# A change to a kernel

A Trainium2 kernel in raw Bass. Each change is traced through the code before it is run; then its result is given, and at the end why.

## The inputs

From the reference program:

~~~python
D_MODEL = 1024
BATCH = 1
SEQ = 1024
DEPTH = 1
N_MIXERS = 2
N_LAYERS_A = (DEPTH + N_MIXERS - 1) // N_MIXERS
N_LAYERS_B = DEPTH // N_MIXERS
N_META = 16
D_RNN = D_MODEL
N_LRU_BLOCKS = 4
LRU_BLOCK = D_RNN // N_LRU_BLOCKS
CONV_WIDTH = 4
LRU_C = 8.0
HEAD_DIM = 64
N_Q_HEADS = D_MODEL // HEAD_DIM
N_KV_HEADS = 4
Q_PER_KV = N_Q_HEADS // N_KV_HEADS
WINDOW = 128
QKV_WIDTH = (N_Q_HEADS + 2 * N_KV_HEADS) * HEAD_DIM
N_BUCKETS = 32
MAX_EXACT = N_BUCKETS // 2
MAX_DISTANCE = WINDOW
N_EXPERTS = 64
TOP_K = 8
N_GROUPS = 8
TOPK_GROUPS = 4
D_EXPERT = 256
D_SHARED = 256
ROUTED_SCALE = 2.5
EXPERT_BLOCK = 256
ALPHA = (2 * DEPTH) ** 0.25
BETA = (8 * DEPTH) ** -0.25
LN_EPS = 1e-5
kernel_name = "hybrid_rglru_swa_sink_moe_deepnorm"
_drawn_inputs = setup_inputs
def setup_inputs(seed: int = 0) -> dict:
    key = jax.random.key(seed)
    ks = jax.random.split(key, 24)
    f32 = jnp.float32
    nrm = lambda k, s, sc: jax.random.normal(k, s, f32) * sc
    u = jax.random.uniform(ks[8], (N_LAYERS_A, D_RNN), f32, minval=0.9, maxval=0.999)
    s8 = u ** (1.0 / LRU_C)
    a_param = jnp.log(s8) - jnp.log1p(-s8)
    return {
        "x": nrm(ks[0], (BATCH, SEQ, D_MODEL), 1.0),
        "meta_tokens": nrm(ks[1], (N_META, D_MODEL), 1.0),
        "rg_w_in": nrm(ks[2], (N_LAYERS_A, D_MODEL, 2 * D_RNN), D_MODEL ** -0.5),
        "rg_b_in": nrm(ks[3], (N_LAYERS_A, 2 * D_RNN), 0.01),
        "rg_conv_w": nrm(ks[4], (N_LAYERS_A, CONV_WIDTH, D_RNN), CONV_WIDTH ** -0.5),
        "rg_conv_b": nrm(ks[5], (N_LAYERS_A, D_RNN), 0.01),
        "rg_w_gates": nrm(ks[6], (N_LAYERS_A, N_LRU_BLOCKS, LRU_BLOCK, 2 * LRU_BLOCK), LRU_BLOCK ** -0.5),
        "rg_b_gates": nrm(ks[7], (N_LAYERS_A, N_LRU_BLOCKS, 2 * LRU_BLOCK), 0.01),
        "rg_a_param": a_param,
        "rg_w_out": nrm(ks[9], (N_LAYERS_A, D_RNN, D_MODEL), D_RNN ** -0.5 * BETA),
        "attn_w_qkv": nrm(ks[10], (N_LAYERS_B, D_MODEL, QKV_WIDTH), D_MODEL ** -0.5),
        "attn_sinks": nrm(ks[11], (N_LAYERS_B, N_Q_HEADS), 1.0),
        "attn_w_o": nrm(ks[12], (N_LAYERS_B, N_Q_HEADS * HEAD_DIM, D_MODEL), (N_Q_HEADS * HEAD_DIM) ** -0.5 * BETA),
        "rel_bias_table": nrm(ks[13], (N_BUCKETS, N_Q_HEADS), 0.5),
        "ln_gain": 1.0 + nrm(ks[14], (DEPTH, 2, D_MODEL), 0.02),
        "ln_bias": nrm(ks[15], (DEPTH, 2, D_MODEL), 0.02),
        "router_w": nrm(ks[16], (DEPTH, D_MODEL, N_EXPERTS), D_MODEL ** -0.5),
        "router_bias": nrm(ks[17], (DEPTH, N_EXPERTS), 0.01),
        "expert_w_gu": nrm(ks[18], (DEPTH, N_EXPERTS, D_MODEL, 2 * D_EXPERT), D_MODEL ** -0.5),
        "expert_w_down": nrm(ks[19], (DEPTH, N_EXPERTS, D_EXPERT, D_MODEL), D_EXPERT ** -0.5 * BETA),
        "shared_w_gu": nrm(ks[20], (DEPTH, D_MODEL, 2 * D_SHARED), D_MODEL ** -0.5),
        "shared_w_down": nrm(ks[21], (DEPTH, D_SHARED, D_MODEL), D_SHARED ** -0.5 * BETA),
    }
def setup_inputs(seed=0):
    import zlib
    import numpy as np
    out = dict(_drawn_inputs(seed))
    spreads = {}
    factors = {'rg_b_gates': 16.76}
    for name, (base, spread) in spreads.items():
        noise = np.random.default_rng([zlib.crc32(name.encode()), seed]).standard_normal(out[name].shape)
        drawn = base * np.exp(spread * noise) if base else spread * noise
        out[name] = __import__('jax').numpy.asarray(drawn.astype(out[name].dtype))
    for name, factor in factors.items():
        out[name] = (out[name] * factor).astype(out[name].dtype)
    return out
~~~

## The kernel

This version passes the check below. Parts that the changes do not touch are left out, as marked.

~~~python
import math
import concourse.bass as bass
import numpy as np
from concourse import mybir
from concourse.alu_op_type import AluOpType as ALU
ACT = mybir.ActivationFunctionType
AX = mybir.AxisListType.X
F32 = mybir.dt.float32
F32R = mybir.dt.float32r
BF16 = mybir.dt.bfloat16
I32 = mybir.dt.int32
U32 = mybir.dt.uint32
P = 128
D = 1024
KT = D // P
N_META = 16
SEQ = 1024
L = N_META + SEQ
CHUNK = 348
LP = 3 * CHUNK
TILES = -(-L // P)
ROWS = [min(P, L - i * P) for i in range(TILES)]
# ... lines 23 to 28 left out
TOP_K = 8
GROUPS = 8
GSIZE = E // GROUPS
TOP_GROUPS = 4
F = 256
FT = F // P
ROUTED_SCALE = 2.5
ALPHA = 2.0 ** 0.25
LN_EPS = 1e-5
BIG = 3e38
BLOCK = 164
REST = BLOCK - P
NB_MAX = -(-L // BLOCK)
STRIDE = NB_MAX * BLOCK
# ... lines 43 to 56 stand in the diff
class SbufMap:
    def __init__(self, nc):
        self.nc = nc
        self.base = -(-nc.sbuf_base // 64) * 64
    def at(self, name, offset, shape, dtype):
        return self.nc.alloc_sbuf_tensor_at(name, list(shape), dtype, offset=self.base + offset)
class Chain:
    def __init__(self, eng, sem):
        self.eng, self.sem, self.n = eng, sem, 0
    def step(self, ins):
        self.n += 1
        ins.then_inc(self.sem, 1)
        self.eng.wait_ge(self.sem, self.n)
def split_product(pe, out, lhs, rhs, first, last):
    pe.matmul(out, lhs[0], rhs[0], start=first, stop=False)
    pe.matmul(out, lhs[0], rhs[1], start=False, stop=False)
    return pe.matmul(out, lhs[1], rhs[0], start=False, stop=last)
def build(nc, hT, h_rows, w_in, chan, w_gates, w_out, ln, router_w, router_b, w_gu, w_down,
          sh_gu, sh_down, out):
# ... lines 76 to 84 stand in the diff
    tri = m.at("tri", o + 512, [P, P], BF16)
    ones = m.at("ones", o + 768, [P, P], BF16)
    iota_e_i = m.at("iota_e_i", o + 1024, [P, E], I32)
    iota_e = m.at("iota_e", o + 1280, [P, E], F32)
    list_start_i = m.at("list_start_i", o + 1536, [P, E], I32)
    list_start = m.at("list_start", o + 1792, [P, E], F32)
# ... lines 91 to 97 stand in the diff
    lru_coef = m.at("lru_coef", o + 5376, [P, 2, KT], F32)
    sp_tmp = m.at("sp_tmp", o + 5440, [P, 4, KT], F32)
    stats = m.at("stats", o + 5568, [P, 2, 6], F32)
    mv = m.at("mv", o + 5632, [P, 2], F32)
# ... lines 102 to 110 stand in the diff
    NW = 3
    win_raw = [m.at(f"win_raw{j}", 66816 + 8192 * j, [P, KT, P], F32) for j in range(NW)]
# ... lines 113 to 126 left out
    pads = m.at("pads", 191488, [P, LIST_COLS, 2], I32)
# ... lines 128 to 146 left out
    h1 = m.at("h1", 166432, [P, TILES, D], F32)
# ... lines 148 to 156 left out
    wd_raw = [m.at(f"wd_raw{j}", 74240 + 16384 * j, [P, FT, D], F32) for j in range(2)]
    wd_lo = [m.at(f"wd_lo{j}", 74240 + 16384 * j, [P, FT, D], F32R) for j in range(2)]
    wd_hi = [m.at(f"wd_hi{j}", 74240 + 16384 * j + 8192, [P, FT, D], F32R) for j in range(2)]
    xg = [m.at(f"xg{j}", 107008 + 8192 * j, [P, 2, D], F32) for j in range(2)]
    ysb = [m.at(f"ysb{j}", 8192 * j, [P, 2, D], F32) for j in range(2)]
    xT = m.at("xT", 16384, [P, KT, 2, BLOCK], F32R)
    gact = m.at("gact", 27136, [P, FT, BLOCK], F32)
    hid = m.at("hid", 28480, [P, FT, BLOCK], F32)
    up_lo = m.at("up_lo", 29824, [P, STEPS, BLOCK], F32)
# ... lines 166 to 178 stand in the diff
    win_loaded = [sem(f"win_loaded{j}") for j in range(NW)]
    win_hi_ready, win_lo_ready = sem("win_hi_ready"), sem("win_lo_ready")
# ... lines 181 to 193 left out
    pool_step = sem("pool_step")
    wout_loaded = sem("wout_loaded")
    wout_hi_ready, wout_lo_ready = sem("wout_hi_ready"), sem("wout_lo_ready")
    dve_steps, pool_n = [], [0]
# ... lines 198 to 201 left out
    with nc.Block() as block:
        @block.sync
        def _(sp):
# ... lines 205 to 219 left out
            for k in range(KT):
                sp.dma_start(hT_raw[:, k, 0:L], hT[k * P:(k + 1) * P, :]).then_inc(hT_loaded[k], 16)
                if k == 0:
                    sp.dma_start(par[:, :], chan).then_inc(par_loaded, 16)
            load_win(1)
# ... lines 225 to 232 stand in the diff
                    load_wg(q // (2 * LT))
            sp.wait_ge(tile_done, PER * (LRU_BLOCKS - 1) + 2 * LT)
# ... lines 235 to 237 left out
        def _(pool):
            s = Chain(pool, pool_step)
            s.step(pool.memset(hT_raw[:, :, L:LP], 0.0))
            s.step(pool.memset(xr[:, :, 0:CONV - 1], 0.0))
            s.step(pool.memset(ident[:, :], 0.0))
            s.step(pool.affine_select(out=ident[:, :], in_=ident[:, :], compare_op=ALU.not_equal,
                                      fill=1.0, base=0, pattern=[[-1, P]], channel_multiplier=1))
            s.step(pool.memset(ones[:, :], 1.0))
            s.step(pool.affine_select(out=tri[:, :], in_=ones[:, :], compare_op=ALU.is_gt,
                                      fill=0.0, base=0, pattern=[[1, P]], channel_multiplier=-1))
            s.step(pool.iota(iota_e_i[:, :], pattern=[[1, E]], base=0, channel_multiplier=0))
            s.step(pool.iota(list_start_i[:, :], pattern=[[STRIDE, E]], base=0,
                             channel_multiplier=0))
            s.step(pool.iota(block_id_i[:, :], pattern=[[1, 1]], base=0, channel_multiplier=1))
            s.step(pool.tensor_copy(iota_e[:, :], iota_e_i[:, :]))
# ... lines 253 to 267 stand in the diff
                pool.tensor_tensor(win_lo[q % NW][:, :, :], win_raw[q % NW][:, :, :],
                                   win_hi[q % NW][:, :, :].bitcast(F32), ALU.subtract
# ... lines 270 to 314 left out
        def _(act):
# ... lines 316 to 333 left out
            act.wait_ge(pool_step, 1)
            for k in range(KT):
                act.wait_ge(hT_loaded[k], 16)
                act.activation(hT_hi[:, k, :], hT_raw[:, k, :], ACT.Copy).then_inc(hT_hi_ready, 1)
# ... lines 338 to 344 left out
            act.wait_ge(pool_step, 2)
            for n in range(LRU_BLOCKS):
# ... lines 347 to 350 left out
                act.activation(wg_hi[:, :, :], wg_raw[:, :, :], ACT.Copy).then_inc(wg_hi_ready, 1)
                for j in range(2 * LT):
# ... lines 353 to 355 left out
                    if j < LT:
                        if n:
                            act.wait_ge(conv_done, LT * (n - 1) + j + 1)
                        act.activation(rows3(xr[:, j, CONV - 1:]), src, ACT.Identity,
                                       bias=par[:, C_BIN + KT + ch:C_BIN + KT + ch + 1]
                                       ).then_inc(tile_read, 1)
                    else:
                        act.activation(rows3(zT[:, ch, :]), src, ACT.Gelu_apprx_tanh,
                                       bias=par[:, C_BIN + ch:C_BIN + ch + 1]
# ... lines 365 to 369 left out
                for j in range(2 * LT, PER):
# ... lines 371 to 374 left out
                    act.activation(rows3(to[:, c, :]), src, ACT.Sigmoid, bias=par[:, b:b + 1]
                                   ).then_inc(tile_read, 1)
                act.wait_ge(tile_read, s + PER)
# ... lines 378 to 383 stand in the diff
                                   scale=lru_coef[:, 0, ch:ch + 1])
                    act.activation(th[:, c, :], gate_a[:, c, :], ACT.Tanh,
                                   scale=lru_coef[:, 1, ch:ch + 1]).then_inc(th_ready, 1)
# ... lines 387 to 393 left out
        def _(dve):
            s = Chain(dve, dve_step)
            dve.wait_ge(pool_step, 1)
            for k in range(KT):
# ... lines 398 to 409 stand in the diff
            dve.wait_ge(par_loaded, 16)
            s.step(dve.tensor_scalar(r, e, 2.0, None, ALU.add))
            s.step(dve.reciprocal(r, r))
            s.step(dve.tensor_tensor(r, e, r, ALU.mult))
            s.step(dve.tensor_tensor(q2, r, r, ALU.mult))
            s.step(dve.tensor_scalar(v, q2, 1.0 / 19, 1.0 / 17, ALU.mult, ALU.add))
            for d in (15, 13, 11, 9, 7, 5, 3, 1):
                s.step(dve.tensor_tensor(v, v, q2, ALU.mult))
                s.step(dve.tensor_scalar(v, v, 1.0 / d, None, ALU.add))
            s.step(dve.scalar_tensor_tensor(v, v, 2.0, r, ALU.mult, ALU.mult))
# ... lines 420 to 422 left out
            dve.tensor_scalar(lru_coef[:, 1, :], v, LRU_C, None, ALU.mult).then_inc(coef_ready, 1)
            for n in range(LRU_BLOCKS):
# ... lines 425 to 437 left out
                for c in range(LT):
# ... lines 439 to 441 left out
                    dve.scalar_tensor_tensor(th[:, c, :], gate_a[:, c, :], 1.0, th[:, c, :],
                                             ALU.add, ALU.mult).then_inc(mult2_ready, 1)
# ... lines 444 to 465 left out
    place_ready, listed = sem("place_ready"), sem("listed")
    pool_steps = pool_n[0]
    cols = lambda i: slice(i * P, i * P + ROWS[i])
# ... lines 469 to 471 left out
                                               sem("sched_loaded"))
# ... lines 473 to 486 stand in the diff
    wgu_hi_ready, wgu_lo_ready = sem("wgu_hi_ready"), sem("wgu_lo_ready")
# ... lines 488 to 493 left out
    def of_block(eng, t, what, top):
        return eng.value_load(sched_row[0:1, bass.ds(t * 4 + what, 1)], min_val=0, max_val=top)
    with nc.Block() as block:
        @block.sync
        def _(sp):
# ... lines 499 to 502 left out
            sp.dma_start(rbias[:, :], router_b.to_broadcast([P, E])).then_inc(b_loaded, 16)
# ... lines 504 to 516 left out
            sp.dma_start(h1_rows[cols(i), :], h1[0:ROWS[i], i, :]).then_inc(h1_stored, 16)
# ... lines 518 to 523 left out
            sp.wait_ge(listed, 16 * TILES * TOP_K)
            n = blocks_to_run(sp)
            with sp.Fori(0, n + 2, 2) as i:
# ... lines 527 to 538 stand in the diff
                    sp.dma_start(wgu_raw[b][:, :, :],
                                 w_gu[bass.ds(e, 1)].rearrange("o (k p) c -> p (o k) c", p=P)
# ... lines 541 to 543 left out
                    sp.dma_start(wd_raw[b][:, :, :],
                                 w_down[bass.ds(e, 1)].rearrange("o (k p) c -> p (o k) c", p=P)
                                 ).then_inc(wd_loaded[b], 16)
        @block.gpsimd
        def _(pool):
            s = Chain(pool, pool_step)
            s.n = pool_steps
            pool.memset(h1T[:, :, L:LP], 0.0).then_inc(z_clear, 1)
            pool.wait_ge(list_cleared, 16)
            def enlist(i):
                r = ROWS[i]
# ... lines 555 to 563 stand in the diff
                    pool.wait_ge(b_loaded, 48)
                s.step(pool.tensor_tensor(h1[0:r, i, :], h1[0:r, i, :], ln_b[0:r, 0, :], ALU.mult))
                pool.tensor_tensor(h1[0:r, i, :], h1[0:r, i, :], ln_b[0:r, 1, :], ALU.add
                                   ).then_inc(norm_ready, 1)
                if i >= 3:
                    enlist(i - 3)
# ... lines 570 to 595 stand in the diff
            fetch(1, 1, 0)
            pool.wait_ge(gathered[0], 32)
            keep_rows(0)
            with pool.Fori(0, n, 2) as i:
                for b in range(2):
                    t = i + b
                    pool.wait_ge(wd_hi_ready, t * FT + FT)
# ... lines 603 to 607 left out
                    pool.wait_ge(y_stored[1 - b], i * 16 + 16 + 16 * b)
                    pool.sem_inc(ysb_free, 1)
# ... lines 610 to 625 stand in the diff
                if i >= 2:
# ... lines 627 to 629 left out
                for k in range(KT):
# ... lines 631 to 633 left out
                    for n in range(2):
                        mm = split_product(pe, bank[:, 2 * (i % 2) + n, :],
# ... lines 636 to 639 left out
            def turn(i):
                r = ROWS[i]
                pe.wait_ge(norm_ready, i + 1)
                if i == 0:
                    pe.wait_ge(consts_ready, 1)
# ... lines 645 to 668 left out
            def shared_up(f, half):
                if f:
                    pe.wait_ge((sh_act, sh_ready)[half], f)
# ... lines 672 to 702 left out
            pe.wait_ge(sh_act, FT)
            pe.wait_ge(sh_ready, FT)
            pe.wait_ge(sched_ready, 1)
            def turn_block(t, b, groups):
                for q in groups:
                    pe.wait_ge(xT_moved, t * QX + max(q, 1))
# ... lines 709 to 720 left out
            with pe.Fori(0, n, 2) as i:
                for b in range(2):
# ... lines 723 to 725 left out
                    pe.wait_ge(hid_ready, t * 2 + 2)
                    for f in range(FT):
                        for half in range(2):
                            for k in range(KT):
                                if f == 0 and half == 0 and k % 2 == 0:
                                    pe.wait_ge(xT_moved, t * QX + k // 2 + 2)
# ... lines 732 to 741 left out
                    for half in range(2):
                        turn_block(t + 1, 1 - b, (2 * half, 2 * half + 1))
                        if half == 0:
                            pe.wait_ge(wd_hi_ready, t * FT + FT)
                            pe.wait_ge(wd_lo_ready, t + 1)
                        for k in range(FT):
                            if half == 0:
                                pe.wait_ge(hid_ready, t * 2 + k + 3)
                            for c in range(2):
                                if k == 0:
                                    pe.wait_ge((y_act, y_dve)[c], t * 2 + half + 2)
# ... lines 753 to 760 left out
        def _(act):
# ... lines 762 to 769 left out
            for i in range(TILES + 2):
# ... lines 771 to 776 left out
                if 0 <= i - 1 < TILES:
# ... lines 778 to 781 left out
                    act.activation(h1T[:, :, cols(t)],
                                   bank[:, 4:6, :].rearrange("p b (k t) -> p (b k) t", t=P)[:, :, 0:r],
                                   ACT.Copy).then_inc(h1T_moved, 1)
# ... lines 785 to 816 left out
            act.wait_ge(sh_up, 2 * FT)
# ... lines 818 to 826 left out
            with act.Fori(0, n, 2) as i:
                for b in range(2):
# ... lines 829 to 840 left out
                    act.wait_ge(wd_loaded[1 - b], i * 8 + 16 + 16 * b)
# ... lines 842 to 852 stand in the diff
        def _(dve):
            s = Chain(dve, dve_step)
            s.n = dve_steps[-1]
            def split_z(i):
                r = ROWS[i]
                dve.wait_ge(z_hi_ready, i + 1)
                dve.tensor_tensor(z_lo[i % 2][:, :, 0:r], zT[:, :, cols(i)],
# ... lines 860 to 876 left out
            def norm_end(i):
# ... lines 878 to 880 left out
                dve.tensor_scalar(h1[0:r, i, :], h1[0:r, i, :], mv[0:r, 0:1], rstd[0:r, 1:2],
                                  ALU.subtract, ALU.mult).then_inc(centred, 1)
            def route(i):
                r = ROWS[i]
                sm = lambda j: small[0:r, j, :]
                dve.wait_ge(scores_ready, i + 1)
                s.step(dve.tensor_tensor(choice[0:r, :], scores[0:r, :], rbias[0:r, :], ALU.add))
                for g in range(GROUPS):
                    ins = dve.max(top_of[0:r, g, :], choice[0:r, g * GSIZE:(g + 1) * GSIZE])
# ... lines 890 to 907 left out
                s.step(dve.max_index(idx_u[0:r, 1, :], sm(5), choice[0:r, :]))
                s.step(dve.tensor_copy(expert[0:r, :], idx_u[0:r, 1, :]))
                s.step(dve.tensor_tensor(
                    hot[0:r, :, :], iota_e[0:r, :].unsqueeze(1).to_broadcast([r, TOP_K, E]),
                    expert[0:r, :].unsqueeze(2).to_broadcast([r, TOP_K, E]), ALU.is_equal))
                s.step(dve.tensor_tensor(
                    picked[0:r, :, :], hot[0:r, :, :],
                    scores[0:r, :].unsqueeze(1).to_broadcast([r, TOP_K, E]), ALU.mult))
                s.step(dve.tensor_reduce(sm(7), picked[0:r, :, :], AX, ALU.add))
# ... lines 917 to 923 stand in the diff
                                      AX, ALU.add).then_inc(mask_ready, 1)
            def places(i):
                r = ROWS[i]
                dve.wait_ge(rank_ready, i + 1)
                dve.tensor_tensor(rowval[0:r, :], list_start[0:r, :],
                                  bank[0:r, 6 + i % 2, E:2 * E], ALU.add).then_inc(rank_read, 1)
# ... lines 930 to 938 left out
            dve.wait_ge(consts_ready, 1)
# ... lines 940 to 954 left out
            def gate_shared(f):
                dve.wait_ge(sh_act, f + 1)
                dve.wait_ge(sh_up, 2 * f + 2)
                dve.tensor_tensor(rows3(sh[:, f, :]), rows3(sg[:, f, :]), bank[:, 3:6, 0:CHUNK],
                                  ALU.mult).then_inc(sh_ready, 1)
# ... lines 960 to 963 left out
            dve.tensor_copy(n_tok, bank[:, 7, 0:E]).then_inc(sched_ready, 1)
# ... lines 965 to 976 left out
            s.step(dve.tensor_scalar(sc(3), sc(0), float(STRIDE), None, ALU.mult))
            s.step(dve.scalar_tensor_tensor(sc(4), sc(2), float(BLOCK), sc(3), ALU.mult, ALU.add))
# ... lines 979 to 981 left out
            s.step(dve.tensor_scalar(sc(6), ends[:, E - 1:E], 1.0, None, ALU.add))
            s.step(dve.tensor_copy(sched_i[:, 3:4], sc(6)))
            s.step(dve.tensor_scalar(sched_i[:, 2:3], sched_i[:, 3:4], 1, 1,
# ... lines 985 to 991 stand in the diff
                gate_shared(f)
# ... lines 993 to 999 left out
            def xT_lo(t, groups):
                for q in groups:
                    dve.wait_ge(xT_hi_ready, t * QX + q + 1)
                    dve.tensor_tensor(xT[:, 2 * q:2 * q + 2, 1, :],
# ... lines 1004 to 1006 left out
                                      ).then_inc(xT_moved, 1)
# ... lines 1008 to 1011 left out
            def hidden(t, f):
                dve.wait_ge(gate_ready, t * 2 + f + 1)
                dve.wait_ge(up_summed, t * STEPS + 2 * f + 2)
                dve.tensor_tensor(hid[:, f, :], gact[:, f, :], up_sum[:, 2 * f + 1, :],
                                  ALU.mult).then_inc(hid_step, 1)
                dve.tensor_tensor(hid_hi[:, f, 0:BLOCK], gact[:, f, :], up_sum[:, 2 * f + 1, :],
                                  ALU.mult).then_inc(dve_hi, 1)
                dve.wait_ge(hid_step, t * 2 + f + 3)
                dve.wait_ge(dve_hi, t * 2 + f + 1)
                dve.tensor_tensor(hid_lo[:, f, 0:BLOCK], hid[:, f, :],
                                  hid_hi[:, f, 0:BLOCK].bitcast(F32), ALU.subtract
                                  ).then_inc(hid_ready, 1)
# ... lines 1024 to 1026 left out
            dve.wait_ge(hid_clear, 2)
# ... lines 1028 to 1030 left out
            with dve.Fori(0, n, 2) as i:
                for b in range(2):
# ... lines 1033 to 1041 left out
                    up_part(t, 3)
                    hidden(t, 1)
# ... lines 1044 to 1094 stand in the diff
            n = blocks_to_run(pool)
# ... lines 1096 to 1129 stand in the diff
            for n, i in enumerate(ORDER):
                r = ROWS[i]
                if n >= 4:
                    pe.wait_ge(sh_read, n - 3)
                for c in range(2):
                    for k in range(FT):
                        mm = pe.matmul(bank[0:r, 2 * (n % 4) + c, :], sh[:, k, cols(i)],
                                       sdn[:, k, c * 512:(c + 1) * 512],
                                       start=(k == 0), stop=(k == FT - 1))
# ... lines 1139 to 1157 stand in the diff
                x = h1[0:r, i, :]
                act.activation(x, x, ACT.Identity, bias=mv[0:r, 0:1], scale=rstd[0:r, 1:2]
                               ).then_inc(normed2, 1)
        @block.vector
# ... lines 1162 to 1167 stand in the diff
                dve.wait_ge(normed2, n + 1)
# ... lines 1169 to 1200 stand in the diff
                                         ALU.mult, ALU.mult).then_inc(rstd2_ready, 1)
            gain(TILES - 1)
# ... lines 1203 to 1235 left out
~~~

## The check

Each version is built for the chip and then run in the instruction-level simulator with its race detector on. The run must end, and the outputs must be finite and agree with the reference within bounds. A version can fail by a data race, a semaphore race, a deadlock, NaN or inf, wrong values, a read of memory that it has not written, or a refusal by the build. The simulator fills memory that was never written with NaN and refuses most reads of bytes that still belong to an earlier tile.

## Change 1, to the kernel above

~~~diff
--- before.py
+++ after.py
@@ -43,14 +43,13 @@
 LIST_COLS = -(-((E + 1) * STRIDE + 2 * BLOCK) // P)
 LIST = LIST_COLS * P
 T_MAX = E + (L * TOP_K) // BLOCK + 1
-PAIRS = L * TOP_K
-PAD = 2048
-assert PAD >= STRIDE + BLOCK and PAD & (PAD - 1) == 0
+WINDOW = 256
+assert WINDOW >= BLOCK and WINDOW & (WINDOW - 1) == 0
+ROW_TILES = -(-(L + WINDOW) // P)
+ALL_ROWS = ROW_TILES * P
 QX = KT // 2
 STEPS = 4
 SEED = 2 * STEPS
-GOT = 3
-DVE_J = 5
 assert STEPS == QX == 2 * FT == 2 * (D // 512)
 C_BIN, C_CW, C_CB, C_BG, C_AP = 0, 16, 48, 56, 72
 C_N = 80
@@ -76,9 +75,9 @@
     m = SbufMap(nc)
     sem = lambda name: nc.alloc_semaphore(name)
     bank = nc.alloc_psum_tensor("bank", [P, 8, 512], F32)
-    h1_rows = nc.dram_tensor("h1_rows", (L + PAD // TOP_K, D), F32).ap()
-    pair_list = nc.dram_tensor("pair_list", (LIST, 2), I32).ap()
-    pair_rows = nc.dram_tensor("pair_rows", (PAIRS + PAD, D), F32).ap()
+    h1_rows = nc.dram_tensor("h1_rows", (ALL_ROWS, D), F32).ap()
+    expert_list = nc.dram_tensor("expert_list", (LIST, 2), I32).ap()
+    routed_rows = nc.dram_tensor("routed_rows", (ALL_ROWS, D), F32).ap()
     sched_dram = nc.dram_tensor("sched_dram", (P, 4), I32).ap()
     o = 203520
     ident = m.at("ident", o, [P, P], F32)
@@ -91,7 +90,6 @@
     block_id = m.at("block_id", o + 2112, [P, 1], F32)
     block_id_i = m.at("block_id_i", o + 2144, [P, 1], I32)
     place = m.at("place", o + 2176, [P, TILES, TOP_K], I32)
-    weight = m.at("weight", o + 2464, [P, TILES, TOP_K], F32)
     rbias = m.at("rbias", o + 2752, [P, E], F32)
     sched_row = m.at("sched_row", o + 3008, [1, 4 * P], I32)
     par = m.at("par", o + 5056, [P, C_N], F32)
@@ -102,9 +100,13 @@
     rstd = m.at("rstd", o + 5664, [P, 2], F32)
     mask = m.at("mask", o + 5696, [P, E], BF16)
     cum = m.at("cum", o + 5824, [P, 2, E], BF16)
-    pair_id = m.at("pair_id", 212192, [P, TILES, TOP_K, 2], I32)
-    pair = [m.at(f"pair{j}", 203328 + 32 * j, [P, 2, 2], I32) for j in range(2)]
+    entry = m.at("entry", 212192, [P, TILES, TOP_K, 2], I32)
+    entry_weight = m.at("entry_weight", 212192, [P, TILES, TOP_K, 2], F32)
+    entries = [m.at(f"entries{j}", 203328 + 32 * j, [P, 2, 2], I32) for j in range(2)]
+    got_weight = [m.at(f"got_weight{j}", 203328 + 32 * j, [P, 2, 2], F32) for j in range(2)]
     to_row = [m.at(f"to_row{j}", 203392 + 32 * j, [P, 2], I32) for j in range(2)]
+    weight = [m.at(f"weight{j}", 203456 + 32 * j, [P, 2], F32) for j in range(2)]
+    blank = m.at("blank", 183136, [P, D], F32)
     hT_raw = m.at("hT_raw", 0, [P, KT, LP], F32)
     hT_lo = m.at("hT_lo", 0, [P, KT, LP], F32R)
     hT_hi = m.at("hT_hi", 33408, [P, KT, LP], F32R)
@@ -166,13 +168,14 @@
     up_sum = m.at("up_sum", 125056, [P, STEPS, BLOCK], F32)
     hid_hi = m.at("hid_hi", 128000, [P, FT, 2 * P], F32R)
     hid_lo = m.at("hid_lo", 130048, [P, FT, 2 * P], F32R)
-    got = [m.at(f"got{j}", 41472 + 32768 * j, [P, TOP_K, D], F32) for j in range(GOT)]
+    routed = m.at("routed", 41472, [P, TILES, D], F32)
     ln_f = m.at("ln_f", 139776, [P, 2, D], F32)
     sdn = m.at("sdn", 147968, [P, FT, D], F32)
-    part_sum = [m.at(f"part_sum{j}", 156160 + 4096 * j, [P, D], F32) for j in range(2)]
     consts_ready = sem("consts_ready")
     places_ready, pads_ready = sem("places_ready"), sem("pads_ready")
     list_cleared = sem("list_cleared")
+    blank_ready, routed_cleared = sem("blank_ready"), sem("routed_cleared")
+    y_stored = [sem(f"y_stored{j}") for j in range(2)]
     par_loaded = sem("par_loaded")
     hT_loaded = [sem(f"hT_loaded{k}") for k in range(KT)]
     hT_hi_ready, hT_lo_ready = sem("hT_hi_ready"), sem("hT_lo_ready")
@@ -225,8 +228,12 @@
             load_win(2)
             load_wg(0)
             sp.wait_ge(pads_ready, 2)
-            sp.dma_start(pair_list.rearrange("(p c) w -> p c w", p=P), pads[:, :, :]
+            sp.wait_ge(blank_ready, 1)
+            sp.dma_start(expert_list.rearrange("(p c) w -> p c w", p=P), pads[:, :, :]
                          ).then_inc(list_cleared, 16)
+            sp.dma_start(routed_rows.rearrange("(p r) d -> p r d", p=P),
+                         blank[:, :].unsqueeze(1).to_broadcast([P, ROW_TILES, D])
+                         ).then_inc(routed_cleared, 16)
             for q in range(NW, N_IN):
                 load_win(q)
                 if q % (2 * LT) == 2 and q > 2 * LT:
@@ -253,15 +260,18 @@
             s.step(pool.tensor_copy(list_start[:, :], list_start_i[:, :]))
             s.step(pool.tensor_copy(block_id[:, :], block_id_i[:, :]))
             s.step(pool.memset(cum[:, 0, :], 0.0))
-            for what in range(2):
-                pool.iota(pads[:, :, what], pattern=[[1, LIST_COLS]], base=0,
-                          channel_multiplier=LIST_COLS).then_inc(places_ready, 1)
+            pool.iota(pads[:, :, 0], pattern=[[1, LIST_COLS]], base=0,
+                      channel_multiplier=LIST_COLS).then_inc(places_ready, 1)
+            pool.memset(pads[:, :, 1], 0).then_inc(pads_ready, 1)
+            pool.memset(blank[:, :], 0.0).then_inc(blank_ready, 1)
             for b in range(2):
-                s.step(pool.memset(pair[b][:, :, :], 0))
-            s.step(pool.iota(pair_id[:, :, :, 0], pattern=[[P, TILES], [0, TOP_K]], base=0,
-                             channel_multiplier=1))
-            pool.iota(pair_id[:, :, :, 1], pattern=[[P * TOP_K, TILES], [1, TOP_K]], base=0,
-                      channel_multiplier=TOP_K).then_inc(consts_ready, 1)
+                s.step(pool.memset(entries[b][:, :, :], 0))
+            pool.wait_ge(blank_ready, 1)
+            pool.dma_start(h1_rows[L:, :].rearrange("(p r) d -> p r d", p=ROWS[-1]),
+                           blank[0:ROWS[-1], :].unsqueeze(1).to_broadcast(
+                               [ROWS[-1], (ALL_ROWS - L) // ROWS[-1], D])).then_inc(y_stored[1], 16)
+            pool.iota(entry[:, :, :, 0], pattern=[[P, TILES], [0, TOP_K]], base=0,
+                      channel_multiplier=1).then_inc(consts_ready, 1)
             def lo_win(q):
                 n, j = divmod(q, 2 * LT)
                 pool.wait_ge(win_hi_ready, q + 1)
@@ -378,6 +388,8 @@
                 if n == 0:
                     act.wait_ge(coef_ready, 1)
                     act.wait_ge(list_cleared, 16)
+                    act.wait_ge(routed_cleared, 16)
+                    act.wait_ge(y_stored[1], 16)
                 for c in range(LT):
                     ch = n * LT + c
                     act.activation(decay[:, c, :], gate_a[:, c, :], ACT.Exp,
@@ -398,12 +410,11 @@
                 dve.wait_ge(hT_hi_ready, k + 1)
                 dve.tensor_tensor(hT_lo[:, k, :], hT_raw[:, k, :], hT_hi[:, k, :].bitcast(F32),
                                   ALU.subtract).then_inc(hT_lo_ready, 1)
-            dve.wait_ge(places_ready, 2)
-            for what, (first, window) in enumerate(((L, PAD // TOP_K), (PAIRS, PAD))):
-                s.step(dve.tensor_scalar(pads[:, :, what], pads[:, :, what], window - 1, None,
-                                         ALU.bitwise_and))
-                dve.tensor_scalar(pads[:, :, what], pads[:, :, what], first, None, ALU.add
-                                  ).then_inc(pads_ready, 1)
+            dve.wait_ge(places_ready, 1)
+            s.step(dve.tensor_scalar(pads[:, :, 0], pads[:, :, 0], WINDOW - 1, None,
+                                     ALU.bitwise_and))
+            dve.tensor_scalar(pads[:, :, 0], pads[:, :, 0], L, None, ALU.add
+                              ).then_inc(pads_ready, 1)
             a, e, r, q2 = par[:, C_AP:C_AP + KT], sp_tmp[:, 0, :], sp_tmp[:, 1, :], sp_tmp[:, 2, :]
             v = sp_tmp[:, 3, :]
             dve.wait_ge(act_step, 2)
@@ -473,14 +484,13 @@
     sh_up, sh_act, sh_ready = sem("sh_up"), sem("sh_act"), sem("sh_ready")
     hid_clear = sem("hid_clear")
     x_turned, up_done, down_done = sem("x_turned"), sem("up_done"), sem("down_done")
-    pair_free = sem("pair_free")
+    entries_free = sem("entries_free")
     xT_moved, hid_ready, hid_step = sem("xT_moved"), sem("hid_ready"), sem("hid_step")
     y_act, y_dve, ysb_free = sem("y_act"), sem("y_dve"), sem("ysb_free")
-    y_stored = [sem(f"y_stored{j}") for j in range(2)]
     rows3 = lambda a: a.rearrange("p (c t) -> p c t", c=3)
     wgu_loaded = [sem(f"wgu_loaded{j}") for j in range(2)]
     wd_loaded = [sem(f"wd_loaded{j}") for j in range(2)]
-    pair_loaded = [sem(f"pair_loaded{j}") for j in range(2)]
+    entries_loaded = [sem(f"entries_loaded{j}") for j in range(2)]
     gathered = [sem(f"gathered{j}") for j in range(2)]
     wd_hi_ready, wd_lo_ready = sem("wd_hi_ready"), sem("wd_lo_ready")
     gate_ready, dve_hi = sem("gate_ready"), sem("dve_hi")
@@ -527,12 +537,12 @@
                 for b in range(2):
                     t = i + b
                     row = of_block(sp, t, 0, LIST - BLOCK)
-                    sp.wait_ge(pair_free, t + 1)
+                    sp.wait_ge(entries_free, t + 1)
                     sp.sem_inc(sp_pass, 1)
-                    sp.dma_start(pair[b][:, 0, :], pair_list[bass.ds(row, P), :]
-                                 ).then_inc(pair_loaded[b], 16)
-                    sp.dma_start(pair[b][0:REST, 1, :], pair_list[bass.ds(row + P, REST), :]
-                                 ).then_inc(pair_loaded[b], 16)
+                    sp.dma_start(entries[b][:, 0, :], expert_list[bass.ds(row, P), :]
+                                 ).then_inc(entries_loaded[b], 16)
+                    sp.dma_start(entries[b][0:REST, 1, :], expert_list[bass.ds(row + P, REST), :]
+                                 ).then_inc(entries_loaded[b], 16)
                     e = of_block(sp, t, 1, E - 1)
                     sp.wait_ge(wgu_lo_ready, t * PARTS + PARTS)
                     sp.sem_inc(sp_pass, 1)
@@ -555,9 +565,9 @@
                 pool.wait_ge(place_ready, i + 1)
                 for j in range(TOP_K):
                     pool.indirect_dma_start(
-                        out=pair_list,
+                        out=expert_list,
                         out_offset=bass.IndirectOffsetOnAxis(ap=place[0:r, i, j:j + 1], axis=0),
-                        in_=pair_id[0:r, i, j, :], in_offset=None).then_inc(listed, 16)
+                        in_=entry[0:r, i, j, :], in_offset=None).then_inc(listed, 16)
             for i, r in enumerate(ROWS):
                 pool.wait_ge(centred, i + 1)
                 if i == 0:
@@ -570,26 +580,23 @@
             pool.wait_ge(z_lo_ready, TILES)
             pool.memset(hid_hi[:, :, :].bitcast(F32), 0.0).then_inc(hid_clear, 1)
             pool.memset(hid_lo[:, :, :].bitcast(F32), 0.0).then_inc(hid_clear, 1)
-            pool.wait_ge(hid_clear, 2)
-            pool.dma_start(h1_rows[L:, :].rearrange("(p r) (b n) -> p (r b) n", p=P, b=2),
-                           hid_hi[:, :, :].bitcast(F32).rearrange("p f t -> p (f t)").unsqueeze(1)
-                           .to_broadcast([P, 2 * PAD // TOP_K // P, 512])).then_inc(y_stored[1], 16)
-            pool.wait_ge(y_stored[1], 16)
             for i in range(TILES - 3, TILES):
                 enlist(i)
             pool_n[0] = s.n
             def fetch(t, b, i):
-                pool.wait_ge(pair_loaded[b], i * 16 + 32)
+                pool.wait_ge(entries_loaded[b], i * 16 + 32)
                 pool.wait_ge(x_turned, t * STEPS + STEPS)
                 pool.sem_inc(pool_pass, 1)
                 for half, r in enumerate((P, REST)):
                     pool.indirect_dma_start(
                         out=xg[b][0:r, half, :], out_offset=None, in_=h1_rows,
-                        in_offset=bass.IndirectOffsetOnAxis(ap=pair[b][0:r, half, 0:1],
+                        in_offset=bass.IndirectOffsetOnAxis(ap=entries[b][0:r, half, 0:1],
                                                             axis=0)).then_inc(gathered[b], 16)
             def keep_rows(b):
-                pool.tensor_copy(to_row[b][:, :], pair[b][:, :, 1]).then_inc(pair_free, 1)
+                pool.tensor_copy(to_row[b][:, :], entries[b][:, :, 0])
+                pool.tensor_copy(weight[b][:, :], got_weight[b][:, :, 1]).then_inc(entries_free, 1)
             pool.wait_ge(sched_loaded, 16)
+            pool.wait_ge(routed_cleared, 16)
             n = blocks_to_run(pool)
             pool.wait_ge(h1_stored, 16 * TILES)
             fetch(0, 0, 0)
@@ -610,16 +617,17 @@
                     pool.wait_ge(gathered[1 - b], i * 16 + 32 + 32 * b)
                     pool.sem_inc(pool_pass, 1)
                     keep_rows(1 - b)
-                    pool.wait_ge(pair_free, t + 4)
+                    pool.wait_ge(entries_free, t + 4)
                     pool.wait_ge(y_act, t * 2 + 4)
                     pool.wait_ge(y_dve, t * 2 + 4)
                     pool.sem_inc(pool_pass, 1)
                     for half, r in enumerate((P, REST)):
                         pool.indirect_dma_start(
-                            out=pair_rows,
+                            out=routed_rows,
                             out_offset=bass.IndirectOffsetOnAxis(ap=to_row[b][0:r, half:half + 1],
                                                                  axis=0),
-                            in_=ysb[b][0:r, half, :], in_offset=None).then_inc(y_stored[b], 16)
+                            in_=ysb[b][0:r, half, :], in_offset=None, compute_op=ALU.add
+                            ).then_inc(y_stored[b], 16)
         @block.tensor
         def _(pe):
             def mix(i):
@@ -842,11 +850,12 @@
                     wd_part(1 - b, 0)
                     up_part(t, 3)
                     act.wait_ge(ysb_free, t + 1)
+                    act.wait_ge(entries_free, t + 3)
                     for half, r in enumerate((P, REST)):
                         move_xT(t + 1, (2 * half, 2 * half + 1))
                         act.wait_ge(down_done, t * STEPS + SEED + 2 * half + 1)
-                        act.activation(ysb[b][0:r, half, 0:512], bank[0:r, 6, :], ACT.Copy
-                                       ).then_inc(y_act, 1)
+                        act.activation(ysb[b][0:r, half, 0:512], bank[0:r, 6, :], ACT.Copy,
+                                       scale=weight[b][0:r, half:half + 1]).then_inc(y_act, 1)
                         if half == 0:
                             wd_part(1 - b, 1)
         @block.vector
@@ -917,7 +926,7 @@
                 s.step(dve.tensor_reduce(sm(8)[:, 0:1], sm(7), AX, ALU.add))
                 s.step(dve.tensor_scalar(sm(8)[:, 1:2], sm(8)[:, 0:1], 1e-20, None, ALU.add))
                 s.step(dve.reciprocal(sm(8)[:, 2:3], sm(8)[:, 1:2]))
-                s.step(dve.tensor_scalar(weight[0:r, i, :], sm(7), sm(8)[:, 2:3], ROUTED_SCALE,
+                s.step(dve.tensor_scalar(entry_weight[0:r, i, :, 1], sm(7), sm(8)[:, 2:3], ROUTED_SCALE,
                                          ALU.mult, ALU.mult))
                 with nc.allow_low_precision(reason="at most one 1 is summed"):
                     dve.tensor_reduce(mask[0:r, :], hot[0:r, :, :].rearrange("p j e -> p e j"),
@@ -985,7 +994,7 @@
                                      ALU.logical_shift_right, ALU.logical_shift_left))
             dve.sem_inc(sched_ready, 2)
             for done_sem, count in ((up_done, SEED), (down_done, SEED), (x_turned, SEED),
-                                    (pair_free, 2), (xT_moved, 1), (hid_ready, FT),
+                                    (entries_free, 2), (xT_moved, 1), (hid_ready, FT),
                                     (hid_step, FT), (wgu_lo_ready, 2 * PARTS), (y_act, 2), (y_dve, 2), (ysb_free, 1)):
                 dve.sem_inc(done_sem, count)
             for f in range(1, FT):
@@ -1044,51 +1053,43 @@
                     xT_lo(t + 1, (0, 1))
                     wgu_part(t + 1, 1 - b, 3)
                     dve.wait_ge(ysb_free, t + 1)
+                    dve.wait_ge(entries_free, t + 3)
                     for half, r in enumerate((P, REST)):
                         if half:
                             xT_lo(t + 1, (2, 3))
                         dve.wait_ge(down_done, t * STEPS + SEED + 2 * half + 2)
-                        dve.tensor_copy(ysb[b][0:r, half, 512:D], bank[0:r, 7, :]
-                                        ).then_inc(y_dve, 1)
+                        dve.tensor_scalar(ysb[b][0:r, half, 512:D], bank[0:r, 7, :],
+                                          weight[b][0:r, half:half + 1], None, ALU.mult
+                                          ).then_inc(y_dve, 1)
     lnf_loaded, sdn_loaded = sem("lnf_loaded"), sem("sdn_loaded")
     stores_done = sem("stores_done")
-    got_ready = [sem(f"got_ready{j}") for j in range(GOT)]
-    sh_down_done, sh_read = sem("sh_down_done"), sem("sh_read")
-    weighed, pool_summed, summed = sem("weighed"), sem("pool_summed"), sem("summed")
-    part_used = sem("part_used")
+    h1_ready = [sem(f"h1_ready{i}") for i in range(TILES)]
+    routed_ready = [sem(f"routed_ready{i}") for i in range(TILES)]
+    sh_down_done, sh_read, summed = sem("sh_down_done"), sem("sh_read"), sem("summed")
     var2_ready, std2_ready, rstd2_ready = sem("var2_ready"), sem("std2_ready"), sem("rstd2_ready")
     normed2, gained = sem("normed2"), sem("gained")
     out_ready, out_stored = sem("out_ready"), sem("out_stored")
-    rest_j = range(DVE_J, TOP_K)
     ORDER = [TILES - 1] + list(range(TILES - 1))
     with nc.Block() as block:
         @block.sync
         def _(sp):
-            def store(n):
-                i = ORDER[n]
+            sp.dma_start(sdn[:, :, :], sh_down.rearrange("(k p) c -> p k c", p=P)
+                         ).then_inc(sdn_loaded, 16)
+            for n, i in enumerate(ORDER):
+                sp.dma_start(h1[0:ROWS[i], i, :], h1_rows[cols(i), :]).then_inc(h1_ready[i], 16)
+                if n == 1:
+                    sp.dma_start(ln_f[:, :, :], ln[2:4, :].unsqueeze(0).to_broadcast([P, 2, D])
+                                 ).then_inc(lnf_loaded, 16)
+                if n == 3:
+                    sp.wait_ge(stores_done, 1)
+                    for j in ORDER:
+                        sp.dma_start(routed[0:ROWS[j], j, :], routed_rows[cols(j), :]
+                                     ).then_inc(routed_ready[j], 16)
+            for n, i in enumerate(ORDER):
                 lo = N_META if i == 0 else 0
                 sp.wait_ge(out_ready, n + 1)
                 sp.dma_start(out[i * P + lo - N_META:i * P + ROWS[i] - N_META, :],
                              h1[lo:ROWS[i], i, :]).then_inc(out_stored, 16)
-            sp.dma_start(sdn[:, :, :], sh_down.rearrange("(k p) c -> p k c", p=P)
-                         ).then_inc(sdn_loaded, 16)
-            sp.wait_ge(stores_done, 1)
-            for n, i in enumerate(ORDER):
-                r = ROWS[i]
-                if n >= GOT:
-                    sp.wait_ge(summed, (n - GOT + 1) * DVE_J)
-                    sp.wait_ge(pool_summed, n - GOT + 1)
-                sp.dma_start(h1[0:r, i, :], h1_rows[cols(i), :]).then_inc(got_ready[n % GOT], 16)
-                sp.dma_start(got[n % GOT][0:r, :, :],
-                             pair_rows[i * P * TOP_K:(i * P + r) * TOP_K, :].rearrange(
-                                 "(p j) d -> p j d", j=TOP_K)).then_inc(got_ready[n % GOT], 16)
-                if n == 0:
-                    sp.dma_start(ln_f[:, :, :], ln[2:4, :].unsqueeze(0).to_broadcast([P, 2, D])
-                                 ).then_inc(lnf_loaded, 16)
-                if n >= 2:
-                    store(n - 2)
-            store(TILES - 2)
-            store(TILES - 1)
             sp.wait_ge(out_stored, 16 * TILES)
         @block.gpsimd
         def _(pool):
@@ -1096,34 +1097,14 @@
             for b in range(2):
                 pool.wait_ge(y_stored[b], n * 16 + 16 * b)
                 pool.wait_ge(gathered[b], n * 16 + 32)
-                pool.wait_ge(pair_loaded[b], n * 16 + 32)
+                pool.wait_ge(entries_loaded[b], n * 16 + 32)
                 pool.wait_ge(wgu_loaded[b], n * 8 + 16)
                 pool.wait_ge(wd_loaded[b], n * 8 + 16)
             pool.sem_inc(stores_done, 1)
-            s = Chain(pool, pool_step)
-            s.n = pool_n[0]
-            def add_rest(n):
-                r, g = ROWS[ORDER[n]], got[n % GOT]
-                for j in rest_j[1:]:
-                    pool.wait_ge(weighed, n * len(rest_j) + (j - DVE_J) + 1)
-                    if j == rest_j[1] and n >= 2:
-                        pool.wait_ge(part_used, n - 1)
-                    first = g[0:r, DVE_J, :] if j == rest_j[1] else part_sum[n % 2][0:r, :]
-                    ins = pool.tensor_tensor(part_sum[n % 2][0:r, :], first, g[0:r, j, :], ALU.add)
-                    if j == rest_j[-1]:
-                        ins.then_inc(pool_summed, 1)
-                    else:
-                        s.step(ins)
-            def bias(n):
-                i = ORDER[n]
+            for n, i in enumerate(ORDER):
                 x = h1[0:ROWS[i], i, :]
                 pool.wait_ge(gained, n + 1)
                 pool.tensor_tensor(x, x, ln_f[0:ROWS[i], 1, :], ALU.add).then_inc(out_ready, 1)
-            for n in range(TILES):
-                add_rest(n)
-                if n:
-                    bias(n - 1)
-            bias(TILES - 1)
         @block.tensor
         def _(pe):
             pe.wait_ge(sdn_loaded, 16)
@@ -1139,19 +1120,8 @@
                 mm.then_inc(sh_down_done, 1)
         @block.scalar
         def _(act):
-            def weigh(n):
-                i = ORDER[n]
-                r = ROWS[i]
-                act.wait_ge(got_ready[n % GOT], 32 * (n // GOT + 1))
-                for j in rest_j:
-                    row = got[n % GOT][0:r, j, :]
-                    act.activation(row, row, ACT.Copy, scale=weight[0:r, i, j:j + 1]
-                                   ).then_inc(weighed, 1)
-            weigh(0)
             for n, i in enumerate(ORDER):
                 r = ROWS[i]
-                if n + 1 < TILES:
-                    weigh(n + 1)
                 act.wait_ge(var2_ready, n + 1)
                 act.activation(rstd[0:r, 0:1], rstd[0:r, 0:1], ACT.Sqrt).then_inc(std2_ready, 1)
                 act.wait_ge(rstd2_ready, n + 1)
@@ -1162,6 +1132,14 @@
         def _(dve):
             s = Chain(dve, dve_step)
             s.n = dve_steps[-1]
+            def add_shared(n):
+                i = ORDER[n]
+                dve.wait_ge(sh_down_done, n + 1)
+                dve.wait_ge(h1_ready[i], 16)
+                halves = h1[0:ROWS[i], i, :].rearrange("p (b n) -> p b n", b=2)
+                b = 2 * (n % 4)
+                dve.scalar_tensor_tensor(halves, halves, ALPHA, bank[0:ROWS[i], b:b + 2, :],
+                                         ALU.mult, ALU.add).then_inc(sh_read, 1)
             def gain(n):
                 i = ORDER[n]
                 x = h1[0:ROWS[i], i, :]
@@ -1169,32 +1147,22 @@
                 if n == 0:
                     dve.wait_ge(lnf_loaded, 16)
                 dve.tensor_tensor(x, x, ln_f[0:ROWS[i], 0, :], ALU.mult).then_inc(gained, 1)
+            add_shared(0)
             for n, i in enumerate(ORDER):
-                r = ROWS[i]
-                x = h1[0:r, i, :]
-                dve.wait_ge(sh_down_done, n + 1)
-                dve.wait_ge(got_ready[n % GOT], 32 * (n // GOT + 1))
-                halves = x.rearrange("p (b n) -> p b n", b=2)
-                b = 2 * (n % 4)
-                dve.scalar_tensor_tensor(halves, halves, ALPHA, bank[0:r, b:b + 2, :],
-                                         ALU.mult, ALU.add).then_inc(sh_read, 1)
+                r, x = ROWS[i], h1[0:ROWS[i], i, :]
                 dve.wait_ge(sh_read, n + 1)
-                for j in range(DVE_J):
-                    dve.scalar_tensor_tensor(x, got[n % GOT][0:r, j, :], weight[0:r, i, j:j + 1],
-                                             x, ALU.mult, ALU.add).then_inc(summed, 1)
-                    dve.wait_ge(summed, n * DVE_J + j + 1)
-                    if j == 0 and n:
-                        gain(n - 1)
-                dve.wait_ge(pool_summed, n + 1)
-                dve.tensor_tensor(x, x, part_sum[n % 2][0:r, :], ALU.add).then_inc(part_used, 1)
-                dve.wait_ge(part_used, n + 1)
-                s.step(dve.bn_stats(stats[0:r, 0, :], x[:, 0:512]))
+                dve.wait_ge(routed_ready[i], 16)
+                dve.tensor_tensor(x, x, routed[0:r, i, :], ALU.add).then_inc(summed, 1)
+                dve.wait_ge(summed, n + 1)
+                dve.bn_stats(stats[0:r, 0, :], x[:, 0:512])
                 s.step(dve.bn_stats(stats[0:r, 1, :], x[:, 512:D]))
                 if n:
-                    dve.wait_ge(normed2, n)
+                    gain(n - 1)
                 s.step(dve.bn_aggr(mv[0:r, :], stats[0:r, :, :]))
                 dve.tensor_scalar(rstd[0:r, 0:1], mv[0:r, 1:2], LN_EPS, None, ALU.add
                                   ).then_inc(var2_ready, 1)
+                if n + 1 < TILES:
+                    add_shared(n + 1)
                 dve.wait_ge(std2_ready, n + 1)
                 s.step(dve.reciprocal(rstd[0:r, 1:2], rstd[0:r, 0:1]))
                 dve.scalar_tensor_tensor(mv[0:r, 0:1], mv[0:r, 0:1], -1.0, rstd[0:r, 1:2],
~~~

### Trace

1. Hunks in order.
- Constants: `WINDOW` 256, `ROW_TILES`, `ALL_ROWS`. DRAM: `expert_list` and `routed_rows` replace the pair tensors.
- SBUF: `entry`/`entry_weight`, `entries`/`got_weight`, `to_row`, `weight[b]`, `blank`, `routed`. `y_stored` moves earlier.
- Block one: a zero fill of `routed_rows` and of `h1_rows[L:]`, pads with a zero second word, two more ACT waits.
- Block two: list entries carry weights, `keep_rows` makes two copies, evacuations scale by `weight[b]`, the scatter gains `compute_op=ALU.add`.
- Block three: h1 and routed rows are loaded whole, with one add per tile. The norm waits are rearranged.

2. Sizes. L = 1040, TILES = 9, last tile 16 rows. L + 256 = 1296 gives `ROW_TILES` = 11 and `ALL_ROWS` = 1408. `h1_rows[L:]` has 368 rows = 16 x 23, matching `p=ROWS[-1]`. `routed_rows` is 128 x 11. The largest pad index is 1040 + 255 = 1295, in bounds.

3. Small buffers. `entries` are 16 bytes at 203328 and 203360, `to_row` 8 bytes at 203392 and 203424, `weight` 8 bytes at 203456 and 203488; `ident` starts at 203520 and h1 ends at 166432 + 36864 = 203296. `entry` takes 9*8*2*4 = 576 bytes, as `pair_id` did. No overlap.

4. Does `blank` land on live data? It covers 183136 to 187232. `pads` is at 191488, 8352 higher, one [P,2,1044] F32 buffer. The block-one declarations are left out. The ACT waits on `list_cleared`, `routed_cleared` and `y_stored[1]` stand just before `decay` and `th` are written, which fits buffers of that size, but the tenant of 183136 is unseen. No printed line conflicts.

5. Pads. Pool fills column 0 and increments `places_ready` once; DVE waits 1, masks, adds L and increments `pads_ready`. Pool zeroes column 1 and increments it too. SP waits for the total of 2, then `blank_ready` 1. No third increment exists, so neither can be missed. The `h1_rows` DMA follows `pool.wait_ge(blank_ready, 1)`. ACT observes 16 on each of the three completions before block two. SP issues both fills before its further window loads, so no cycle forms.

6. Who writes weights? Pool writes `entry[...,0]`; DVE writes column 1 through F32 alias `entry_weight`, inside `s.step`, so it has completed before DVE later signals `place_ready`. `enlist` waits for that. Both words travel as I32 bits and come back through `got_weight`. Pads have bits 0, weight 0.0. Rows 36 to 127 of `entries[b][:,1,:]` were zeroed by memset, so `keep_rows` reads no unwritten bytes.

7. Does `keep_rows` free the list early? Only the second copy increments `entries_free`. The Trainium skill's GPSIMD page says a core starts instruction N+1 when its share of N is done and completion needs all eight cores; thus the second completion covers the first copy. The count still rises by one per call: seed 2, block 0 makes 3, block t makes t+3. SP's `t + 1` and Pool's `t + 4` agree.

8. Evacuation. ACT and DVE wait `entries_free >= t + 3`: t=0 needs 3, t=1 needs 4, t=n-1 needs n+2. Block t is kept in Pool trip t-1 before that trip waits for its `y_act` and `y_dve`, so the new wait asks for nothing behind it. `weight[b]` is rewritten in Pool trip t+1, after trip t waited `y_act >= 2t+4` and `y_dve >= 2t+4`: both halves of both readers are done. `to_row[b]` is rewritten only after the `y_stored` wait of trip t+1. ACT Copy with a per-partition scale and a DVE tensor_scalar with one PSUM input are legal operands.

9. Can accumulating scatters overlap on one row? The skill's DMA page warns that an accumulate beside another access of the same bytes loses data. Trip b=0 waits `y_stored[1] >= 16i + 16`: the initial 16 plus 32 per earlier odd block is exactly 16 + 16i. Trip b=1 waits `y_stored[0] >= 16i + 32`, the even block included. With i=0: 16 and 32; with i=4: 80 and 96. Thus blocks are serial. The two halves of one block run together, but hold one expert's distinct tokens plus pads from 164 consecutive positions modulo 256, all distinct. Each destination was zeroed first.

10. Dropping `hid_clear` and its DMA on Pool: the DVE wait for `hid_clear` 2 remains, and `h1_rows[L:]` is now zeroed in block one. Gathers of pads read zeros.

11. Block three loads. Tiles 8, 0, 1, 2 of h1 and `ln_f` are now issued before `stores_done`; `routed` loads come after it. SP's last block-two trips prefetch block n+1 into `wgu_raw[1]` and `wd_raw[1]`, whose completion only Pool checks. `wd_raw` lies within 74240 to 98816, away from h1. `routed` spans 41472 to 78336 and is guarded. Does `wgu_raw[1]` lie under 166432 to 178720 or 199200 to 203296? Its declaration is left out, so this stays unproved. The DRAM rows of h1 were complete, by `h1_stored` on Pool.

12. Block three arithmetic. `add_shared(n+1)` waits `sh_down_done` n+2 and its own `h1_ready`; PE reuses a bank pair after `sh_read` n-3. For n=4 PE waits 1, for n=8 it waits 5; DVE issues those without waiting on later PE work. Removing the direct `normed2` wait is covered: `gain(n-1)` waits `normed2 >= n` before `bn_aggr` rewrites `mv`. The first `bn_stats` lacks a step, but the following stepped one is on strict FIFO DVE and precedes the aggregate. `summed` n+1 orders the add before statistics. Store waits `out_ready` n+1 after Pool's bias. The last tile gets its final `gain` after the loop.

13. Weighing: the riskiest visible access is the read-modify-write scatter into `routed_rows`, closed by the alternating `y_stored` waits and the distinct pad window. Remaining doubt sits with early h1 loads against the unseen `wgu_raw` address, and with `blank`. No printed line yields a fault, so the forecast is a pass, with a data race as the main alternative.

Verdict before the run: it passes the check (chance of passing: 73 in 100).

### Result

The version read memory that it had not written, or went out of bounds.

~~~text
RuntimeError: Attempt to read data for sbuf tensor entry_69 (id: 26) accessed memory that's potentially conflicting with
  - entry_weight_70 (line 61, 
~~~

## Trying a fix

The message, cut after `line 61,`, names a read of `entry_69` whose bytes conflict with `entry_weight_70`. These are separate allocations at 212192. Pool first writes word 0 through `entry`. `route` then writes word 1 through `entry_weight`, so those bytes pass to the F32 tensor. `enlist` next sends `entry[0:r, i, j, :]`, both words, and the second word no longer belongs to `entry`. Adding the `entry_weight` allocation set this off; no count or wait is missing. The repair must give both words one owner while DVE still writes float bits: an F32 view by `bitcast`, as elsewhere, keeps the list format and all uses. `got_weight` repeats the slip: Pool's memset and SP's DMA fill `entries`, then `keep_rows` reads them through another tensor, so it becomes a view too.

~~~diff
--- before.py
+++ after.py
@@ -102,7 +102,7 @@
     cum = m.at("cum", o + 5824, [P, 2, E], BF16)
     entry = m.at("entry", 212192, [P, TILES, TOP_K, 2], I32)
-    entry_weight = m.at("entry_weight", 212192, [P, TILES, TOP_K, 2], F32)
+    entry_weight = entry[:, :, :, :].bitcast(F32)
     entries = [m.at(f"entries{j}", 203328 + 32 * j, [P, 2, 2], I32) for j in range(2)]
-    got_weight = [m.at(f"got_weight{j}", 203328 + 32 * j, [P, 2, 2], F32) for j in range(2)]
+    got_weight = [e[:, :, :].bitcast(F32) for e in entries]
     to_row = [m.at(f"to_row{j}", 203392 + 32 * j, [P, 2], I32) for j in range(2)]
     weight = [m.at(f"weight{j}", 203456 + 32 * j, [P, 2], F32) for j in range(2)]
~~~

Both views now belong to the tensors that the DMAs read and fill, so neither `enlist` nor `keep_rows` crosses allocations, and bits, addresses and semaphore counts stay as they were. Indexing a bitcast view with an integer is the small new build risk. The run stopped before the block loop, so a fault there or after it may have been hidden: the early h1 loads against the unseen `wgu_raw` address, or the accumulating scatter. The traced waits for these look complete, which makes a pass more likely. Chance of passing: 76 in 100.

The patched version passed the check.

The pass confirms that `entry` read through one name is accepted, and that the early h1 loads and the accumulating scatter, left as they were, also pass; the patched version was not run on a chip. Addresses, bytes and waits are unchanged, so the patch only quiets the check and gives up nothing. No run tested the `got_weight` hunk alone, so that it was needed is likely, not proven.

## Why change 1 failed

The deciding rule comes from the stated check and the message: most reads of bytes last written under another tensor's name are refused, and this DMA's read of `entry` was. Before the change `pair_id` was one I32 tensor written by Pool alone, and `weight` had its own F32 bytes, so no read crossed names.

For this fault only the checker objects. The SBUF page of the Trainium skill describes an operand as a start address with steps and counts, so a tensor's name has no part in it. Both forms are 4-byte and aligned.

The trace in hindsight. Step 6 failed. It quoted "DVE writes column 1 through F32 alias `entry_weight`" and concluded "Both words travel as I32 bits and come back through `got_weight`". It argued the order and the bit pattern, and assumed that the checker lets bytes written under one name be read under another. Step 3 added "No overlap", which is false for the aliases: `entry_weight` covers all 576 bytes of `entry`, and each `got_weight[j]` covers its `entries[j]`.

The printed code showed the custom. Reinterpreted data is read by a cast of the tensor that was written, as in `win_hi[q % NW][:, :, :].bitcast(F32)`. Step 13 consequently ranked the accumulating scatter first and found no fault. The doubts in steps 4 and 11 are not borne out by the simulator: the patched version keeps `blank` and the early h1 loads.

To carry over. When a change gives one SBUF address a second tensor name through which the same data is to be written or read, whether or not the dtype differs, check for each read which name last wrote those bytes; correct order and identical bits do not satisfy this checker, while a `.bitcast` of the one tensor did.
